# A change to a kernel

A Trainium2 kernel in Tile for eight cores. Each change is traced through the code before it is run; then its result is given, and at the end why.

## The inputs

From the reference program:

~~~python
D_MODEL = 1024
BATCH = 1
SEQ = 512
DEPTH = 1
GRID_W = 64
HEAD_DIM = 64
NA_HEADS = 8
NA_WIN_H = 8
NA_WIN_W = 16
GQA_HEADS = 8
GQA_KV_HEADS = 2
Q_BLOCK = 128
ROPE_THETA = 10000.0
PEER_HEADS = 8
PEER_NKEYS = 128
PEER_EXPERTS = PEER_NKEYS * PEER_NKEYS
PEER_QDIM = 256
PEER_HALF = PEER_QDIM // 2
PEER_TOPK = 16
PEER_CHUNK = 128
EPS = 1e-6
NA_WIDTH = NA_HEADS * HEAD_DIM
GQA_Q_WIDTH = GQA_HEADS * HEAD_DIM
GQA_KV_WIDTH = GQA_KV_HEADS * HEAD_DIM
IN_SPLITS = (NA_WIDTH, NA_WIDTH, NA_WIDTH, GQA_Q_WIDTH, GQA_KV_WIDTH, GQA_KV_WIDTH, D_MODEL, D_MODEL)
IN_WIDTH = sum(IN_SPLITS)
IN_SPLIT_POINTS = tuple(int(p) for p in np.cumsum(IN_SPLITS)[:-1])
kernel_name = "hybrid_natten_gqa_peer_encoder"
_drawn_inputs = setup_float32
def setup_float32(seed: int = 0) -> dict:
    key = jax.random.key(0)
    ks = jax.random.split(key, 16)
    f32 = jnp.float32
    nrm = lambda k, shape, scale: jax.random.normal(k, shape, f32) * scale
    return {
        "x": nrm(ks[0], (BATCH, SEQ, D_MODEL), 1.0),
        "norm1_g": 1.0 + nrm(ks[1], (DEPTH, D_MODEL), 0.1),
        "w_in": nrm(ks[2], (DEPTH, D_MODEL, IN_WIDTH), D_MODEL ** -0.5),
        "na_rpb": nrm(ks[3], (DEPTH, NA_HEADS, 2 * NA_WIN_H - 1, 2 * NA_WIN_W - 1), 0.5),
        "gqa_q_norm_g": 1.0 + nrm(ks[4], (DEPTH, HEAD_DIM), 0.1),
        "gqa_k_norm_g": 1.0 + nrm(ks[5], (DEPTH, HEAD_DIM), 0.1),
        "w_proj_a": nrm(ks[6], (DEPTH, NA_WIDTH, D_MODEL), NA_WIDTH ** -0.5),
        "w_proj_b": nrm(ks[7], (DEPTH, GQA_Q_WIDTH, D_MODEL), GQA_Q_WIDTH ** -0.5),
        "w_out": nrm(ks[8], (DEPTH, D_MODEL, D_MODEL), D_MODEL ** -0.5),
        "norm2_g": 1.0 + nrm(ks[9], (DEPTH, D_MODEL), 0.1),
        "peer_w_q": nrm(ks[10], (DEPTH, D_MODEL, PEER_HEADS * PEER_QDIM), D_MODEL ** -0.5),
        "peer_sub_keys": nrm(ks[11], (DEPTH, PEER_HEADS, 2, PEER_NKEYS, PEER_HALF), PEER_HALF ** -0.5),
        "peer_u": nrm(ks[12], (DEPTH, PEER_EXPERTS, D_MODEL), D_MODEL ** -0.5),
        "peer_v": nrm(ks[13], (DEPTH, PEER_EXPERTS, D_MODEL), PEER_HEADS ** -0.5),
        "norm_f_g": 1.0 + nrm(ks[14], (D_MODEL,), 0.1),
    }
def setup_float32(seed=0):
    import zlib
    import numpy as np
    out = dict(_drawn_inputs(seed))
    spreads = {}
    factors = {'gqa_q_norm_g': 4.656, 'gqa_k_norm_g': 4.395}
    for name, (base, spread) in spreads.items():
        noise = np.random.default_rng([zlib.crc32(name.encode()), seed]).standard_normal(out[name].shape)
        drawn = base * np.exp(spread * noise) if base else spread * noise
        out[name] = jnp.asarray(drawn.astype(out[name].dtype))
    for name, factor in factors.items():
        out[name] = (out[name] * factor).astype(out[name].dtype)
    return out
def setup_inputs():
    return {k: jnp.asarray(v).astype(jnp.bfloat16) for k, v in setup_float32(0).items()}
~~~

## The kernel

This version passes the check below. Lines that stand in the diff are not repeated here, as marked.

~~~python
import numpy as np
import ml_dtypes
from concourse import mybir
import concourse.bass as bass
from concourse.kernels.custom_comms.mesh import tile_mesh_alltoall_device, tile_mesh_allgather_device
# ... lines 6 to 11 stand in the diff
OP = mybir.AluOpType
AX = mybir.AxisListType
NEG = -1e30
EPS = 1e-6
def input_shard_spec():
    return {
# ... lines 18 to 23 stand in the diff
    inv = 10000.0 ** (-np.arange(16, dtype=np.float32) / 16)
    t = np.arange(512)
    ang = np.stack([(t // 64)[:, None] * inv, (t % 64)[:, None] * inv], 1).astype(np.float32)
    cos, sin = np.cos(ang), np.sin(ang)
    c = np.stack([cos, cos], 2).reshape(512, 64)
    s = np.stack([-sin, sin], 2).reshape(512, 64)
    rope = np.stack([c, s], 1).reshape(4, 128, 2, 64).transpose(1, 2, 0, 3)
    q = np.arange(64)
    st = np.clip(q - 8, 0, 48)
    win = (q[None, :] >= st[:, None]) & (q[None, :] < st[:, None] + 16)
    msk = np.where(win, 0.0, NEG).astype(np.float32)
# ... lines 35 to 49 stand in the diff
        tc.sbuf_pool(name="sb", bufs=1) as sb,
# ... lines 51 to 57 stand in the diff
        base = {"k": 0, "t": K0, "u": K0 + 32768, "q": K0 + 65536, "w": K0 + 98304, "a": K0 + 131072}
        def mk(name, shape, dt, reg, at=None):
            n = int(np.prod(shape[1:])) * esz[dt]
            n = (n + 31) // 32 * 32
            if at is None:
                at = cur[reg]
                cur[reg] += n
            MX[reg] = max(MX.get(reg, (0, '')), (at + n, name))
            return sb.tile(shape, dt, name=name, tag=name, offset=base[reg] + at)
        def tp(name):
            return ps.tile([128, 1024], BF, name=name, tag="tp", bufs=2)
        def mm(name):
            return ps.tile([128, 512], F32, name=name, tag="mm", bufs=6)
        def bcast(ap, shape):
# ... lines 72 to 88 stand in the diff
        xT = mk("xT", [128, 8, 512], BF, "a")
        wr = mk("wr", [128, 8, 640], BF, "a")
        whi = mk("whi", [128, 8, 640], BF, "a")
        wlo = mk("wlo", [128, 8, 128], BF, "a")
        ropet = mk("ropet", [128, 2, 4, 64], F32, "a")
        gqk = mk("gqk", [128, 2, 64], BF, "a")
        ropeC = mk("ropeC", [128, 4, 2, 64], F32, "a")
        ropeS = mk("ropeS", [128, 4, 2, 64], F32, "a")
        T2 = mk("T2", [128, 14, 64], BF, "a")
# ... lines 98 to 179 stand in the diff
        qaT = mk("qaT", [64, 512], BF, "a")
        kaT = mk("kaT", [64, 512], BF, "a")
        send1 = mk("send1", [128, 8, 192], BF, "a")
        pq = mm("pqk")
        for n in range(8):
            T.matmul(pq[:], lhsT=whi[:, n, 0:128], rhs=xT[:, n, :], start=(n == 0), stop=(n == 7))
        V.scalar_tensor_tensor(qaT[:], pq[0:64, :], 0.125, Rb[0:64, :], OP.mult, OP.mult)
        V.tensor_tensor(kaT[:], pq[64:128, :], Rb[64:128, :], OP.mult)
        CS = [128, 4, 64]
        for j in range(2):
            P.tensor_tensor(ropeC[:, :, j, :], ropet[:, 0], gqk[:, j, :].unsqueeze(1).to_broadcast(CS), OP.mult)
            gsw = gqk[:, j, :].rearrange("p (s h i) -> p s h i", s=2, h=2)
            for h in range(2):
                for s in range(2):
                    P.tensor_tensor(
                        ropeS[:, :, j, s * 32 + h * 16:s * 32 + h * 16 + 16],
                        ropet[:, 1, :, s * 32 + h * 16:s * 32 + h * 16 + 16],
                        gsw[:, s, 1 - h, :].unsqueeze(1).to_broadcast([128, 4, 16]), OP.mult)
        AO = 0
        sq32 = mk("sq32", [128, 8, 64], F32, "a", at=AO)
        qn = mk("qn", [128, 8, 64], F32, "a", at=AO + 2048)
        t1 = mk("t1", [128, 8, 64], F32, "a", at=AO + 4096)
        t2 = mk("t2", [128, 8, 64], F32, "a", at=AO + 6144)
        ms = mk("ms", [128, 4, 2], F32, "k")
        r2 = mk("r2", [128, 4], F32, "k")
        qkv = qk32[:].rearrange("p a j d -> p (a j) d")
        V.tensor_tensor(sq32[:], qkv, qkv, OP.mult)
# ... lines 207 to 214 stand in the diff
        qv = qn[:].rearrange("p b (s h i) -> p (b s) h i", s=2, h=2)
        sv = ropeS[:].rearrange("p a j (s h i) -> p (a j s) h i", s=2, h=2)
        tv = t2[:].rearrange("p b (s h i) -> p (b s) h i", s=2, h=2)
        for h in range(2):
            P.tensor_tensor(tv[:, :, h, :], qv[:, :, 1 - h, :], sv[:, :, h, :], OP.mult)
        V.tensor_tensor(t1[:], t1[:], t2[:], OP.add)
        r32 = t1[:].rearrange("p (a j) d -> p a j d", j=2)
        X1 = mk("X1", [128, 4, 2, 64], BF, "a")
        X2 = mk("X2", [128, 4, 2, 64], BF, "a")
        X3 = mk("X3", [128, 4, 64], BF, "a")
        V.tensor_copy(X1[:, :, 0, :], r32[:, :, 0, :])
        V.tensor_copy(X2[:, :, 0, :], r32[:, :, 1, :])
        S.copy(X2[:, :, 1, :], r32[:, :, 1, :])
        V.tensor_tensor(X1[:, :, 1, :], r32[:, :, 0, :], X1[:, :, 0, :], OP.subtract)
        V.tensor_tensor(X3[:], r32[:, :, 1, :], X2[:, :, 0, :], OP.subtract)
        X1T = mk("X1T", [128, 512], BF, "a")
        X2T = mk("X2T", [128, 512], BF, "a")
        X3T = mk("X3T", [64, 512], BF, "a")
        tx = tp("tx")
        ty = tp("ty")
        for a in range(4):
            T.transpose(tx[:, a * 128:(a + 1) * 128], X1[:, a].rearrange("p j d -> p (j d)"), ident)
            T.transpose(tx[:, 512 + a * 128:512 + (a + 1) * 128], X2[:, a].rearrange("p j d -> p (j d)"), ident)
            T.transpose(ty[0:64, a * 128:(a + 1) * 128], X3[:, a], ident)
        V.tensor_copy(X1T[:], tx[:, 0:512])
        S.copy(X2T[:], tx[:, 512:1024])
        V.tensor_copy(X3T[:], ty[0:64, 0:512])
        V.tensor_tensor(T2[:], T2[:], wmask.unsqueeze(1).to_broadcast([128, 14, 64]), OP.add)
        T2f = T2[:].rearrange("p x w -> p (x w)")
        for gi in range(2):
            pg = mm(f"pg{gi}")
            for n in range(8):
                T.matmul(pg[:], lhsT=whi[:, n, 384 + gi * 128:512 + gi * 128], rhs=xT[:, n, :], start=(n == 0), stop=(n == 7))
            gt = mk(f"gt{gi}", [128, 512], F32, "a", at=(24576, dgo)[gi])
            V.tensor_tensor(gt[:], pg[:], Rb[:], OP.mult)
            S.activation(send1[:, :, 64 + gi * 64:128 + gi * 64], gt[:].rearrange("p (s t) -> p s t", s=8), ACT.Tanh, scale=0.5)
        Pm = [mk(f"Pm{i}", [128, 4, 512], BF, "a", at=16384 + i * 4096) for i in range(2)]
        PT = [mk(f"PT{i}", [128, 4, 4, 128], BF, "a", at=8192 + i * 4096) for i in range(2)]
        nmx = mk("nmx", [128, 2, 4], F32, "k")
        nms = mk("nms", [128, 2, 4], F32, "k")
        sm = mk("sm", [128, 4, 2], F32, "k")
        py = mm("py")
        for at in range(2):
            for j in range(4):
                sp = mm(f"s{at}{j}")
                js = slice(j * 128, (j + 1) * 128)
                if at == 0:
                    T.matmul(sp[:], lhsT=qaT[:, js], rhs=kaT[:], start=True, stop=False)
                    T.matmul(sp[:], lhsT=ident, rhs=T2f[:, (6 - 2 * j) * 64:(14 - 2 * j) * 64], start=False, stop=True)
                else:
                    T.matmul(sp[:], lhsT=X1T[:, js], rhs=X2T[:], start=True, stop=False)
                    T.matmul(sp[:], lhsT=X1T[0:64, js], rhs=X3T[:], start=False, stop=True)
                sc = 1.0 if at == 0 else 0.125
                V.tensor_reduce(nmx[:, at, j:j + 1], sp[:], AX.X, OP.max)
                V.tensor_scalar(nms[:, at, j:j + 1], nmx[:, at, j:j + 1], -sc, None, OP.mult)
                S.activation(Pm[at][:, j, :], sp[:], ACT.Exp, bias=nms[:, at, j:j + 1], scale=sc, accum_out=sm[:, j, at:at + 1])
            for jj in range(2):
                t = tp(f"pt{at}{jj}")
                for j in range(2):
                    for k in range(4):
                        T.transpose(t[:, (j * 4 + k) * 128:(j * 4 + k + 1) * 128], Pm[at][:, 2 * jj + j, k * 128:(k + 1) * 128], ident)
                (V.tensor_copy if jj == 0 else S.copy)(PT[at][:, 2 * jj:2 * jj + 2].rearrange("p j k q -> p (j k q)"), t[:])
            for j in range(4):
                for k in range(4):
                    T.matmul(py[:, j * 128 + at * 64:j * 128 + at * 64 + 64], lhsT=PT[at][:, j, k, :], rhs=Vt[:, k, at * 64:at * 64 + 64], start=(k == 0), stop=(k == 3))
        V.reciprocal(sm[:], sm[:])
        yn = mk("yn", [128, 4, 128], BF, "a", at=26624)
        V.tensor_tensor(yn[:].rearrange("p j (a d) -> p (j a) d", a=2), py[:].rearrange("p (b d) -> p b d", d=64),
                        sm[:].rearrange("p j a -> p (j a)").unsqueeze(2).to_broadcast([128, 8, 64]), OP.mult)
        t = tp("yt")
        for j in range(4):
            T.transpose(t[:, j * 128:(j + 1) * 128], yn[:, j, :], ident)
        V.tensor_copy(send1[:, :, 0:64], t[:, 0:512].rearrange("p (s t) -> p s t", s=8))
        recv1 = mk("recv1", [128, 8, 192], BF, "a", at=4096)
        tile_mesh_alltoall_device(tc, recv1[:], send1[:], replica_groups=ALL)
        t = tp("xo")
# ... lines 291 to 308 stand in the diff
        m2 = mk("m2", [128, 512], F32, "a")
        mT = mk("mT", [128, 8, 64], BF, "a")
        pa, pb = mm("pa"), mm("pb")
        for n in range(8):
            for r in range(8):
                for pz, lo in ((pa, 0), (pb, 64)):
                    T.matmul(pz[:, n * 64:(n + 1) * 64], lhsT=wab[lo:lo + 64, r, n * 128:(n + 1) * 128], rhs=recv1[lo:lo + 64, r, 0:64], start=(r == 0), stop=(r == 7))
        V.scalar_tensor_tensor(m1[:].rearrange("p (r t) -> p r t", r=8), recv1[:, :, 64:128], 1.0, pa[:].rearrange("p (r t) -> p r t", r=8), OP.add, OP.mult)
        V.scalar_tensor_tensor(m2[:].rearrange("p (r t) -> p r t", r=8), recv1[:, :, 128:192], 1.0, pb[:].rearrange("p (r t) -> p r t", r=8), OP.add, OP.mult)
        V.tensor_tensor(mT[:].rearrange("p r t -> p (r t)"), m1[:], m2[:], OP.add)
        px = mm("px")
        for n in range(8):
            for k in range(8):
                T.matmul(px[:, n * 64:(n + 1) * 64], lhsT=wout[:, k, n * 128:(n + 1) * 128], rhs=mT[:, k, :], start=(k == 0), stop=(k == 7))
        x1f = x1T[:].rearrange("p n t -> p (n t)")
        V.scalar_tensor_tensor(x1f, px[:], 0.5, xownT[:].rearrange("p n t -> p (n t)"), OP.mult, OP.add)
# ... lines 325 to 435 stand in the diff
            d = rtt[ch]
            sh = [128, 128, 32]
            V.tensor_tensor(Aoh[:], iotaF[:], d["idx"][:, 0, :].unsqueeze(1).to_broadcast(sh), OP.is_equal)
            V.tensor_tensor(Boh[:], iotaF[:], d["idx"][:, 1, :].unsqueeze(1).to_broadcast(sh), OP.is_equal)
            V.tensor_tensor(Boh[:], Boh[:], d["idx"][:, 2, :].unsqueeze(1).to_broadcast(sh), OP.mult)
            for b in range(8):
                pg = mm(f"pG{ch}{b}")
                for k in range(4):
                    tt = b * 4 + k
                    T.matmul(pg[:, k * 128:(k + 1) * 128], lhsT=Boh[:, :, tt], rhs=Aoh[:, :, tt], start=True, stop=True)
                (V.tensor_copy if b % 4 == 3 else S.copy)(
                    gs[ch][:].rearrange("p s i t -> p (s i) t")[:, :, b * 4:(b + 1) * 4], pg[:].rearrange("p (t i) -> p i t", t=4))
            tile_mesh_alltoall_device(tc, gr[ch][:].rearrange("p r i t -> p r (i t)"), gs[ch][:].rearrange("p s i t -> p s (i t)"), replica_groups=ALL)
        def act_tiles(lo, hi):
            for i in range(lo, hi):
                pz = mm(f"pact{i}")
                for n in range(8):
                    T.matmul(pz[:].rearrange("p (r t) -> p r t", r=8), lhsT=uT[:, n, i * 128:(i + 1) * 128], rhs=xg[:, :, n, :], start=(n == 0), stop=(n == 7))
                S.activation(act[:, i, :], pz[:], ACT.Gelu)
# ... lines 455 to 463 stand in the diff
        hid = [mk("hid0", [128, 16, 256], BF, "a", at=24576), hid1]
        orv = [mk(f"orv{c}", [128, 8, 256], BF, "a", at=24576 + 8192 + c * 4096) for c in range(2)]
        yl = [mk(f"yl{c}", [128, 8, 32], BF, "a", at=c * 512) for c in range(2)]
        fin = []
        for c in range(2):
# ... lines 469 to 475 stand in the diff
            h = hid[ch]
            for q in range(4):
                V.tensor_tensor(
                    h[:, q * 4:q * 4 + 4, :].rearrange("p i (r t) -> p i r t", r=8),
                    act[:, q * 4:q * 4 + 4, :].rearrange("p i (r t) -> p i r t", r=8)[:, :, :, ch * 32:(ch + 1) * 32],
                    gr[ch][:, :, q * 4:q * 4 + 4, :].rearrange("p r i t -> p i r t"), OP.mult)
            for n2 in range(4):
                po = mm(f"po{ch}{n2}")
# ... lines 484 to 490 stand in the diff
        def finish(ch):
            f = fin[ch]
            ts = slice(ch * 32, (ch + 1) * 32)
            pr = mm(f"pred{ch}")
            for r in range(8):
# ... lines 496 to 507 stand in the diff
                q, nn = n // 2, n % 2
                T.transpose(t[q * 32:(q + 1) * 32, nn * 128:(nn + 1) * 128], yl[ch][:, n, :], ident, tile_position=(0, q * 32))
            V.tensor_copy(f["ys"][:], t[:, 0:256])
            tile_mesh_allgather_device(tc, yr[ch][:], f["ys"][:], "R P F -> S P R F", replica_groups=ALL)
            ov = outs[0][0].rearrange("(r c t) (q f) -> c q t r f", c=2, t=32, q=4)
            for q in range(4):
                nc.sync.dma_start(out=ov[ch, q], in_=yr[ch][q * 32:(q + 1) * 32])
        experts(0)
        experts(1)
        finish(0)
        finish(1)
~~~

## The check

Each version is built for the chip and then run in the instruction-level simulator with its race detector on. The run must end, and the outputs must be finite and agree with the reference within bounds. A version can fail by a data race, a semaphore race, a deadlock, NaN or inf, wrong values, a read of memory that it has not written, or a refusal by the build. The simulator fills memory that was never written with NaN and refuses most reads of bytes that still belong to an earlier tile. Tile gives a tile its slot at its first write; tiles of one tag take their slots in the order in which the code first writes them, while other ready work may be reordered; a deadlock over slots is found when the kernel is built.

## Change 1, to the kernel above

~~~diff
--- before.py
+++ after.py
@@ -6,6 +6,8 @@
 BF = mybir.dt.bfloat16
 F32 = mybir.dt.float32
 U32 = mybir.dt.uint32
+I32 = mybir.dt.int32
+SYNC = mybir.DependencyInfo(mybir.DependencyClass.Sync, mybir.DependencyReason.DATA)
 ALL = [list(range(8))]
 A8 = ("core_a", "core_b", "hbm")
 ACT = mybir.ActivationFunctionType
@@ -18,6 +20,8 @@
         "peer_u": (None, A8, None),
         "peer_v": (None, A8, None),
         "na_rpb": (None, A8, None, None),
+        "peer_w_q": (None, None, A8),
+        "peer_sub_keys": (None, A8, None, None, None),
     }
 def _tables():
     bf = ml_dtypes.bfloat16
@@ -35,15 +39,13 @@
     msk = np.concatenate([msk, msk], 0)
     iota = np.broadcast_to(np.arange(128, dtype=np.float32), (128, 128))
     cb = np.concatenate([np.eye(128, dtype=np.float32), np.ones((128, 128), np.float32), iota, msk], 1)
-    cf = np.concatenate([np.eye(128, dtype=np.float32), np.ones((128, 128), np.float32)], 1)
-    return np.ascontiguousarray(rope, dtype=np.float32), cb.astype(bf), np.ascontiguousarray(cf)
+    return np.ascontiguousarray(rope, dtype=np.float32), cb.astype(bf)
 def kernel(tc, ins, outs):
     nc = tc.nc
     V, S, T, P = nc.vector, nc.scalar, nc.tensor, nc.gpsimd
-    rope_np, cb_np, cf_np = _tables()
+    rope_np, cb_np = _tables()
     rope_d = nc.inline_tensor(rope_np, name="ropetab")
     cb_d = nc.inline_tensor(cb_np, name="cbtab")
-    cf_d = nc.inline_tensor(cf_np, name="cftab")
     pid = nc.sync.partition_id()
     kvo = (pid // 4) * 64
     with (
@@ -51,7 +53,7 @@
         tc.psum_pool(name="ps", bufs=1) as ps,
         tc.tile_pool(name="dr", bufs=1, space=bass.MemoryType.DRAM) as dr,
     ):
-        esz = {BF: 2, F32: 4, U32: 4}
+        esz = {BF: 2, F32: 4, U32: 4, I32: 4}
         MX = {}
         cur = {"k": 0, "a": 0, "w": 0, "q": 0, "u": 0}
         K0 = 16384
@@ -72,17 +74,15 @@
             return ap.to_broadcast(shape)
         cb = mk("cb", [128, 448], BF, "k")
         ident, ones, iota, wmask = cb[:, 0:128], cb[:, 128:256], cb[:, 256:384], cb[:, 384:448]
-        cf = mk("cf", [128, 256], F32, "k")
-        identf, onesf = cf[:, 0:128], cf[:, 128:256]
-        g1 = mk("g1", [128, 8], BF, "k")
-        g2 = mk("g2", [128, 8], BF, "k")
-        gf = mk("gf", [128, 8], BF, "k")
-        g1f = mk("g1f", [128, 8], F32, "k")
-        g2f = mk("g2f", [128, 8], F32, "k")
-        gff = mk("gff", [128, 8], F32, "k")
-        halfm = mk("halfm", [128, 64], F32, "k")
-        keys = mk("keys", [128, 16, 128], BF, "k")
-        KT = mk("KT", [128, 16, 128], BF, "k")
+        identf = mk("identf", [128, 128], F32, "k")
+        onesf = mk("onesf", [128, 128], F32, "k")
+        gro = mk("gro", [24, 128], BF, "k")
+        gcol = mk("gcol", [128, 24], F32, "k")
+        g1f, g2f, gff = gcol[:, 0:8], gcol[:, 8:16], gcol[:, 16:24]
+        iou = mk("iou", [128, 128], U32, "k")
+        code = mk("code", [128, 80], U32, "k")
+        keys = mk("keys", [128, 2, 128], BF, "k")
+        KT = mk("KT", [128, 2, 128], BF, "k")
         x1T = mk("x1T", [128, 8, 64], F32, "k")
         xownT = mk("xownT", [128, 8, 64], BF, "k")
         x = mk("x", [128, 4, 1024], BF, "a")
@@ -98,82 +98,103 @@
         zrow = mk("zrow", [128, 128], BF, "a")
         xin = ins["x"][0].rearrange("(a p) d -> p a d", p=128)
         w_in = ins["w_in"][0].rearrange("(n p) c -> p n c", p=128)
-        for a in range(4):
-            nc.sync.dma_start(out=x[:, a, :], in_=xin[:, a, :])
+        for a in range(2):
+            nc.sync.dma_start(out=x[:, 2 * a:2 * a + 2, :], in_=xin[:, 2 * a:2 * a + 2, :])
         nc.scalar.dma_start(out=cb[:], in_=cb_d[:, :])
-        nc.scalar.dma_start(out=cf[:], in_=cf_d[:, :])
-        nc.scalar.dma_start(out=g1[:], in_=ins["norm1_g"][0].rearrange("(n p) -> p n", p=128), allow_slow_non_contiguous=True)
-        for off, src in ((256, pid * 64 + 1536), (320, kvo + 2048), (192, kvo + 2176), (128, pid * 64 + 1024), (0, pid * 64), (64, pid * 64 + 512)):
-            nc.sync.dma_start(out=wr[:, :, off:off + 64], in_=w_in[:, :, bass.ds(src, 64)])
-        for off, src in ((384, pid * 128 + 2304), (512, pid * 128 + 3328)):
-            nc.sync.dma_start(out=wr[:, :, off:off + 128], in_=w_in[:, :, bass.ds(src, 128)])
+        for j, g in enumerate((ins["norm1_g"][0], ins["norm2_g"][0], ins["norm_f_g"])):
+            nc.scalar.dma_start(out=gro[j * 8:j * 8 + 8, :], in_=g.rearrange("(n p) -> n p", p=128))
+        P.memset(zrow[0:15, :], NEG)
+        nc.scalar.dma_start(out=zrow[0:15, 48:79], in_=ins["na_rpb"][0, 0])
+        nc.sync.dma_start(out=wr[:, :, 192:256], in_=w_in[:, :, bass.ds(pid * 64 + 1536, 64)])
+        for j in range(2):
+            nc.sync.dma_start(out=wr[:, :, 256 + 64 * j:320 + 64 * j], in_=w_in[:, :, bass.ds(kvo + 2048 + 128 * j, 64)])
+        for j in (2, 0, 1):
+            nc.sync.dma_start(out=wr[:, :, 64 * j:64 * j + 64], in_=w_in[:, :, bass.ds(pid * 64 + 512 * j, 64)])
+        zd = dr.tile([15, 8192], BF, name="zd")
+        nc.scalar.dma_start(out=zd[:, :].rearrange("x (r s) -> x r s", s=128), in_=zrow[0:15, :].unsqueeze(1).to_broadcast([15, 64, 128]))
         nc.scalar.dma_start(out=ropet[:], in_=rope_d[:, :, :, :])
         nc.scalar.dma_start(out=gqk[:, 0, :], in_=ins["gqa_q_norm_g"][0:1, :].to_broadcast([128, 64]))
         nc.scalar.dma_start(out=gqk[:, 1, :], in_=ins["gqa_k_norm_g"][0:1, :].to_broadcast([128, 64]))
-        P.memset(zrow[0:15, :], NEG)
-        nc.scalar.dma_start(out=zrow[0:15, 48:79], in_=ins["na_rpb"][0, 0])
-        zd = dr.tile([15, 8192], BF, name="zd")
-        nc.scalar.dma_start(out=zd[:, :].rearrange("x (r s) -> x r s", s=128), in_=zrow[0:15, :].unsqueeze(1).to_broadcast([15, 64, 128]))
         for rr in range(2):
             nc.scalar.dma_start(
                 out=T2[64 * rr:64 * rr + 64, :, :],
                 in_=zd[1 - rr:15 - rr, 63:8191].rearrange("x (c s) -> c x s", s=127)[:, :, 0:64],
             )
-        xown = mk("xown", [64, 1024], BF, "k", at=cur["k"])
-        cur["k"] += 2048
-        nc.sync.dma_start(out=xown[:], in_=ins["x"][0, bass.ds(pid * 64, 64), :])
-        nc.scalar.dma_start(out=g2[:], in_=ins["norm2_g"][0].rearrange("(n p) -> p n", p=128), allow_slow_non_contiguous=True)
-        nc.scalar.dma_start(out=gf[:], in_=ins["norm_f_g"].rearrange("(n p) -> p n", p=128), allow_slow_non_contiguous=True)
-        nc.sync.dma_start(out=keys[:], in_=ins["peer_sub_keys"][0].rearrange("h p n c -> n (h p) c"))
+        for j in range(2):
+            wlast = nc.sync.dma_start(out=wr[:, :, 384 + 128 * j:512 + 128 * j], in_=w_in[:, :, bass.ds(pid * 128 + 2304 + 1024 * j, 128)])
+        xown = mk("xown", [64, 1024], BF, "k")
         wab = mk("wab", [128, 8, 1024], BF, "w")
         wout = mk("wout", [128, 8, 1024], BF, "w")
-        nc.sync.dma_start(out=wab[0:64], in_=ins["w_proj_a"][0].rearrange("(r p) d -> p r d", p=64))
-        nc.sync.dma_start(out=wab[64:128], in_=ins["w_proj_b"][0].rearrange("(r p) d -> p r d", p=64))
-        nc.sync.dma_start(out=wout[:], in_=ins["w_out"][0].rearrange("(n p) d -> p n d", p=128))
         u_in = ins["peer_u"][0].rearrange("(i p) d -> p i d", p=128)
         v_in = ins["peer_v"][0].rearrange("(i p) d -> p i d", p=128)
-        un = [mk(f"un{i}", [128, 1024], BF, "u") for i in range(16)]
-        wq = mk("wq", [128, 8, 2048], BF, "q")
-        wq_in = ins["peer_w_q"][0].rearrange("(n p) c -> p n c", p=128)
-        for i in range(16):
-            nc.sync.dma_start(out=un[i][:], in_=u_in[:, i, :])
-        for n in range(8):
-            nc.sync.dma_start(out=wq[:, n, :], in_=wq_in[:, n, :])
-        V.tensor_copy(g1f[:], g1[:])
-        V.memset(halfm[:], -0.5)
+        un = [mk(f"un{i}", [128, 4, 1024], BF, "u") for i in range(4)]
+        wq = mk("wq", [128, 8, 256], BF, "q")
+        def late_loads(after):
+            first = nc.sync.dma_start(out=xown[:], in_=ins["x"][0, bass.ds(pid * 64, 64), :])
+            tc.add_manual_dep(first.ins, after.ins.name, SYNC, reason="load order")
+            nc.sync.dma_start(out=wab[0:64], in_=ins["w_proj_a"][0].rearrange("(r p) d -> p r d", p=64))
+            nc.sync.dma_start(out=wab[64:128], in_=ins["w_proj_b"][0].rearrange("(r p) d -> p r d", p=64))
+            nc.sync.dma_start(out=wout[:], in_=ins["w_out"][0].rearrange("(n p) d -> p n d", p=128))
+            nc.sync.dma_start(out=keys[:], in_=ins["peer_sub_keys"][0, 0].rearrange("p n c -> n p c"))
+            nc.sync.dma_start(out=wq[:], in_=ins["peer_w_q"][0].rearrange("(n p) c -> p n c", p=128))
+            for i in range(4):
+                nc.sync.dma_start(out=un[i][:], in_=u_in[:, 4 * i:4 * i + 4, :])
+        P.iota(iou[:], [[1, 128]], base=0, channel_multiplier=0)
+        P.iota(code[:, 0:64], [[16, 8], [1, 8]], base=0, channel_multiplier=0)
+        P.iota(code[:, 64:72], [[1, 8]], base=8, channel_multiplier=0)
+        P.iota(code[:, 72:80], [[16, 8]], base=128, channel_multiplier=0)
+        V.memset(onesf[:], 1.0)
+        V.tensor_copy(identf[:], ident)
+        def rsqrt(y, v, tmp):
+            yi, ti = y.bitcast(I32), tmp.bitcast(U32)
+            V.tensor_scalar(ti, v.bitcast(U32), 1, None, OP.logical_shift_right)
+            V.tensor_scalar(yi, tmp.bitcast(I32), -1.0, float(0x5F3759DF), OP.mult, OP.add)
+            for _ in range(3):
+                V.tensor_tensor(tmp, y, y, OP.mult)
+                V.scalar_tensor_tensor(tmp, tmp, -0.5, v, OP.mult, OP.mult)
+                V.scalar_tensor_tensor(y, tmp, 1.5, y, OP.add, OP.mult)
         Ta = base["a"]
         ssq = mk("ssq", [128, 4], F32, "k")
         sqj = mk("sqj", [128, 1024], BF, "a", at=26624)
         for a in range(4):
             S.activation(sqj[:], x[:, a, :], ACT.Square, accum_out=ssq[:, a:a + 1])
         rstd = mk("rstd", [128, 4], F32, "k")
-        V.tensor_scalar(rstd[:], ssq[:], 1.0 / 1024, EPS, OP.mult, OP.add)
-        P.tensor_tensor(rstd[:], rstd[:], halfm[:, 0:4], OP.pow)
+        vv = mk("vv", [128, 8], F32, "k")
+        vt_ = mk("vt_", [128, 8], F32, "k")
+        V.tensor_scalar(vv[:, 0:4], ssq[:], 1.0 / 1024, EPS, OP.mult, OP.add)
+        rsqrt(rstd[:], vv[:, 0:4], vt_[:, 0:4])
+        gtp = tp("gtp")
+        T.transpose(gtp[:, 0:24], gro[:], ident[0:24, 0:24])
+        V.tensor_copy(gcol[:], gtp[:, 0:24])
         for a in range(4):
             t = tp(f"xt{a}")
             for n in range(8):
                 T.transpose(t[:, n * 128:(n + 1) * 128], x[:, a, n * 128:(n + 1) * 128], ident)
             (V.tensor_copy if a % 2 == 0 else S.copy)(xT[:, :, a * 128:(a + 1) * 128], t[:].rearrange("p (n t) -> p n t", n=8))
         for n in range(8):
-            V.tensor_scalar(whi[:, n, :], wr[:, n, :], g1f[:, n:n + 1], None, OP.mult)
-        for n in range(8):
-            V.scalar_tensor_tensor(wlo[:, n, :], wr[:, n, 256:384], g1f[:, n:n + 1], whi[:, n, 256:384], OP.mult, OP.subtract)
+            V.tensor_scalar(whi[:, n, 192:384], wr[:, n, 192:384], g1f[:, n:n + 1], None, OP.mult)
+            V.scalar_tensor_tensor(wlo[:, n, :], wr[:, n, 192:320], g1f[:, n:n + 1], whi[:, n, 192:320], OP.mult, OP.subtract)
+        for n in range(8):
+            V.tensor_scalar(whi[:, n, 0:192], wr[:, n, 0:192], g1f[:, n:n + 1], None, OP.mult)
+        for n in range(8):
+            wscale = V.tensor_scalar(whi[:, n, 384:640], wr[:, n, 384:640], g1f[:, n:n + 1], None, OP.mult)
+        late_loads(wscale)
         dgo = cur["a"]
         dg = mk("dg", [128, 4, 128], F32, "a")
         Rb = mk("Rb", [128, 512], F32, "a")
         rbp = mm("rbp")
         for a in range(4):
-            V.tensor_scalar(dg[:, a, :], identf, rstd[:, a:a + 1], None, OP.mult)
-            T.matmul(rbp[:, a * 128:(a + 1) * 128], lhsT=onesf, rhs=dg[:, a, :], start=True, stop=True)
+            V.tensor_scalar(dg[:, a, :], identf[:], rstd[:, a:a + 1], None, OP.mult)
+            T.matmul(rbp[:, a * 128:(a + 1) * 128], lhsT=onesf[:], rhs=dg[:, a, :], start=True, stop=True)
         S.copy(Rb[:], rbp[:])
         Vt = mk("Vt", [128, 4, 128], BF, "a")
         qk32 = mk("qk32", [128, 4, 2, 64], F32, "a")
         for a in range(4):
             pp = mm(f"nat{a}")
             for n in range(8):
-                T.matmul(pp[:, 0:128], lhsT=xT[:, n, a * 128:(a + 1) * 128], rhs=whi[:, n, 128:256], start=(n == 0), stop=(n == 7))
-            for n in range(8):
-                T.matmul(pp[:, 128:256], lhsT=xT[:, n, a * 128:(a + 1) * 128], rhs=whi[:, n, 256:384], start=(n == 0), stop=False)
+                T.matmul(pp[:, 0:128].rearrange("p (a b) -> p a b", b=64), lhsT=xT[:, n, a * 128:(a + 1) * 128], rhs=whi[:, n, 128:512].rearrange("p (a b) -> p a b", b=192)[:, :, 0:64], start=(n == 0), stop=(n == 7))
+            for n in range(8):
+                T.matmul(pp[:, 128:256], lhsT=xT[:, n, a * 128:(a + 1) * 128], rhs=whi[:, n, 192:320], start=(n == 0), stop=False)
                 T.matmul(pp[:, 128:256], lhsT=xT[:, n, a * 128:(a + 1) * 128], rhs=wlo[:, n, :], start=False, stop=(n == 7))
             S.activation(Vt[:, a, :], pp[:, 0:128], ACT.Copy, scale=rstd[:, a:a + 1])
             V.tensor_copy(qk32[:, a], pp[:, 128:256].rearrange("p (a d) -> p a d", a=2))
@@ -207,8 +228,8 @@
         V.tensor_reduce(ms[:].rearrange("p a j -> p (a j)"), sq32[:], AX.X, OP.add)
         V.scalar_tensor_tensor(r2[:], rstd[:], 1.0 / 64, rstd[:], OP.mult, OP.mult)
         V.tensor_tensor(ms[:], ms[:], r2[:].unsqueeze(2).to_broadcast([128, 4, 2]), OP.mult)
-        V.tensor_scalar(ms[:], ms[:], EPS, None, OP.add)
-        P.tensor_tensor(ms[:], ms[:], halfm[:, 0:8].rearrange("p (a j) -> p a j", j=2), OP.pow)
+        V.tensor_scalar(vv[:], ms[:].rearrange("p a j -> p (a j)"), EPS, None, OP.add)
+        rsqrt(ms[:].rearrange("p a j -> p (a j)"), vv[:], vt_[:])
         V.tensor_tensor(ms[:], ms[:], rstd[:].unsqueeze(2).to_broadcast([128, 4, 2]), OP.mult)
         V.tensor_tensor(qn[:], qkv, ms[:].rearrange("p a j -> p (a j)").unsqueeze(2).to_broadcast([128, 8, 64]), OP.mult)
         V.tensor_tensor(t1[:], qn[:], ropeC[:].rearrange("p a j d -> p (a j) d"), OP.mult)
@@ -291,18 +312,15 @@
         for n in range(8):
             T.transpose(t[:, n * 64:(n + 1) * 64], xown[:, n * 128:(n + 1) * 128], ident[0:64, 0:64])
         V.tensor_copy(xownT[:].rearrange("p n t -> p (n t)"), t[:, 0:512])
-        for kk in range(2):
-            t = tp(f"kt{kk}")
-            for k in range(8):
-                T.transpose(t[:, k * 128:(k + 1) * 128], keys[:, kk * 8 + k, :], ident)
-            S.copy(KT[:, kk * 8:kk * 8 + 8].rearrange("p k n -> p (k n)"), t[:])
-        V.tensor_copy(g2f[:], g2[:])
-        V.tensor_copy(gff[:], gf[:])
+        t = tp("kt")
+        for k in range(2):
+            T.transpose(t[:, k * 128:(k + 1) * 128], keys[:, k, :], ident)
+        S.copy(KT[:].rearrange("p k n -> p (k n)"), t[:, 0:256])
         uT = sb.tile([128, 8, 2048], BF, name="uT", tag="uT", offset=base["t"])
         def u_tile(i):
             t = tp(f"ut{i}")
             for n in range(8):
-                T.transpose(t[:, n * 128:(n + 1) * 128], un[i][:, n * 128:(n + 1) * 128], ident)
+                T.transpose(t[:, n * 128:(n + 1) * 128], un[i // 4][:, i % 4, n * 128:(n + 1) * 128], ident)
             S.copy(uT[:, :, i * 128:(i + 1) * 128], t[:].rearrange("p (n e) -> p n e", n=8))
         cur["a"] = 40960
         m1 = mk("m1", [128, 512], F32, "a")
@@ -325,111 +343,111 @@
         sqb = mk("sqb", [128, 8, 64], BF, "a")
         S.activation(sqb[:].rearrange("p n t -> p (n t)"), x1f, ACT.Square)
         x1g = mk("x1g", [128, 8, 64], F32, "a")
-        V.tensor_tensor(x1g[:], x1T[:], g2f[:].unsqueeze(2).to_broadcast([128, 8, 64]), OP.mult)
+        V.tensor_tensor(x1g[:], x1T[:], g2f.unsqueeze(2).to_broadcast([128, 8, 64]), OP.mult)
         pss = mm("pss")
         for n in range(8):
             T.matmul(pss[:, 0:64], lhsT=ones, rhs=sqb[:, n, :], start=(n == 0), stop=(n == 7))
         rs2 = mk("rs2", [128, 64], F32, "a")
-        V.tensor_scalar(rs2[:], pss[:, 0:64], 1.0 / 1024, EPS, OP.mult, OP.add)
-        P.tensor_tensor(rs2[:], rs2[:], halfm[:], OP.pow)
+        rv = mk("rv", [128, 64], F32, "a")
+        rt_ = mk("rt_", [128, 64], F32, "a")
+        V.tensor_scalar(rv[:], pss[:, 0:64], 1.0 / 1024, EPS, OP.mult, OP.add)
+        rsqrt(rs2[:], rv[:], rt_[:])
         x1nT = mk("x1nT", [128, 8, 64], BF, "a")
         V.tensor_tensor(x1nT[:], x1g[:], rs2[:].unsqueeze(1).to_broadcast([128, 8, 64]), OP.mult)
         xg = mk("xg", [128, 8, 8, 64], BF, "a", at=0)
         tile_mesh_allgather_device(tc, xg[:].rearrange("p r n t -> p r (n t)"), x1nT[:].rearrange("p n t -> p (n t)"), "R P F -> S P R F", replica_groups=ALL)
         for i in range(16):
             u_tile(i)
-        qT = mk("qT", [128, 16, 64], BF, "a")
-        for hf in range(2):
-            pqq = mm(f"pq{hf}")
-            for k in range(8):
-                for n in range(8):
-                    hp = hf * 8 + k
-                    T.matmul(pqq[:, k * 64:(k + 1) * 64], lhsT=wq[:, n, hp * 128:(hp + 1) * 128], rhs=x1nT[:, n, :], start=(n == 0), stop=(n == 7))
-            (V.tensor_copy if hf == 0 else S.copy)(qT[:, hf * 8:hf * 8 + 8].rearrange("p k t -> p (k t)"), pqq[:])
+        qT = mk("qT", [128, 2, 512], BF, "a")
+        for p in range(2):
+            pqq = mm(f"pq{p}")
+            for n in range(8):
+                T.matmul(pqq[:].rearrange("p (r t) -> p r t", r=8), lhsT=wq[:, n, p * 128:(p + 1) * 128], rhs=xg[:, :, n, :], start=(n == 0), stop=(n == 7))
+            (V.tensor_copy if p == 0 else S.copy)(qT[:, p, :], pqq[:])
         act = mk("act", [128, 16, 512], BF, "a", at=8192)
-        cur["a"] = 8192 + 16384
-        a_lim = 40960
         iotaF = mk("iotaF", [128, 128, 32], BF, "w", at=0)
         Aoh = mk("Aoh", [128, 128, 32], BF, "w", at=8192)
         Boh = mk("Boh", [128, 128, 32], BF, "w", at=16384)
         hid1 = mk("hid1", [128, 16, 256], BF, "w", at=24576)
         P.tensor_copy(iotaF[:], iota.unsqueeze(2).to_broadcast([128, 128, 32]))
-        ebase = mk("ebase", [128, 32], F32, "k")
-        V.memset(ebase[:], float(np.e))
-        gsend, grecv = [], []
         def rt(name, shape, dt):
             return mk(name, shape, dt, "a")
+        a_lim = 40960
+        a_c = cur["a"]
         cur["a"] = 24576
         rtt = {}
         for ch in range(2):
             rtt[ch] = dict(
-                sc=rt(f"sc{ch}", [128, 4, 128], F32), tmp=rt(f"tmp{ch}", [128, 4, 128], F32),
-                cand=rt(f"cand{ch}", [128, 2, 256], F32), cand2=rt(f"candb{ch}", [128, 2, 256], F32),
+                sc=rt(f"sc{ch}", [128, 4, 128], U32), tmp=rt(f"tmp{ch}", [128, 4, 128], F32),
+                cand=rt(f"cand{ch}", [128, 2, 80], F32), candp=rt(f"candp{ch}", [128, 2, 80], U32), cand2=rt(f"candb{ch}", [128, 80], F32),
             )
         assert cur["a"] <= a_lim
-        cur["a"] = 40960 + 2048 + 2048 + 1024 + 1024 + 2048 + 256 + 1024 + 2048
+        cur["a"] = a_c
         for ch in range(2):
             rtt[ch].update(
-                v16=rt(f"v16{ch}", [128, 4, 16], F32), i16=rt(f"i16{ch}", [128, 4, 16], U32), if16=rt(f"if16{ch}", [128, 2, 2, 16], BF),
-                bs=rt(f"bs{ch}", [128, 2, 16], F32), bp=rt(f"bp{ch}", [128, 2, 16], U32), ab=rt(f"ab{ch}", [128, 2, 32], U32),
-                abf=rt(f"abf{ch}", [128, 2, 32], BF), oh=rt(f"oh{ch}", [128, 32, 16], BF), pr=rt(f"pr{ch}", [128, 32, 16], BF),
-                ijg=rt(f"ijg{ch}", [128, 3, 32], BF), dif=rt(f"dif{ch}", [128, 2, 16], F32), z=rt(f"z{ch}", [128, 2], F32),
-                ijf=rt(f"ijf{ch}", [128, 2, 32], F32), idx=rt(f"idx{ch}", [128, 3, 32], BF),
+                v16=rt(f"v16{ch}", [128, 4, 16], F32), i16=rt(f"i16{ch}", [128, 4, 16], U32), if16=rt(f"if16{ch}", [128, 4, 16], BF),
+                bs=rt(f"bs{ch}", [128, 2, 16], F32), ab=rt(f"ab{ch}", [128, 2, 2, 16], U32),
+                abf=rt(f"abf{ch}", [128, 4, 16], BF), oh=rt(f"oh{ch}", [128, 64, 16], BF), pr=rt(f"pr{ch}", [128, 64, 16], BF),
+                ij=rt(f"ij{ch}", [128, 4, 16], BF), gg=rt(f"gg{ch}", [128, 2, 16], BF), dif=rt(f"dif{ch}", [128, 2, 16], F32),
+                th=rt(f"th{ch}", [128, 2, 16], F32), dn=rt(f"dn{ch}", [128, 2, 16], F32), z=rt(f"z{ch}", [128, 2], F32),
+                snd=rt(f"snd{ch}", [16, 8, 3, 32], BF), idx=rt(f"idx{ch}", [128, 3, 32], BF),
             )
         osend = [mk(f"osend{ch}", [128, 8, 8, 32], BF, "q", at=ch * 8192) for ch in range(2)]
         def routing(ch):
             d = rtt[ch]
             psc = mm(f"psc{ch}")
-            for hq in range(4):
-                for hg in range(2):
-                    for p in range(2):
-                        hp = (hg * 4 + hq) * 2 + p
-                        g = hg * 2 + p
-                        T.matmul(psc[hq * 32:(hq + 1) * 32, g * 128:(g + 1) * 128], lhsT=qT[:, hp, ch * 32:(ch + 1) * 32], rhs=KT[:, hp, :], start=True, stop=True, tile_position=(0, hq * 32))
-            S.copy(d["sc"][:].rearrange("p g n -> p (g n)"), psc[:])
+            for m in range(2):
+                for p in range(2):
+                    g = m * 2 + p
+                    T.matmul(psc[:, g * 128:(g + 1) * 128], lhsT=qT[:, p, :].rearrange("p (r t) -> p r t", r=8)[:, m * 4:m * 4 + 4, ch * 32:(ch + 1) * 32], rhs=KT[:, p, :], start=True, stop=True)
+            V.scalar_tensor_tensor(d["sc"][:], psc[:].bitcast(U32).rearrange("p (g n) -> p g n", g=4), 0xFFFFFF80,
+                                   iou[:].unsqueeze(1).to_broadcast([128, 4, 128]), OP.bitwise_and, OP.bitwise_or)
+            scf = d["sc"][:].bitcast(F32)
+            v = d["v16"]
             for g in range(4):
-                sc, v = d["sc"][:, g, :], d["v16"]
-                V.max(v[:, g, 0:8], sc)
-                V.max_index(d["i16"][:, g, 0:8], v[:, g, 0:8], sc)
-                V.match_replace(d["tmp"][:, g, :], v[:, g, 0:8], sc, -3e38)
+                V.max(v[:, g, 0:8], scf[:, g, :])
+                V.match_replace(d["tmp"][:, g, :], v[:, g, 0:8], scf[:, g, :], -3e38)
                 V.max(v[:, g, 8:16], d["tmp"][:, g, :])
-                V.max_index(d["i16"][:, g, 8:16], v[:, g, 8:16], d["tmp"][:, g, :])
-            v4 = d["v16"][:].rearrange("p (h q) k -> p h q k", q=2)
-            for hg in range(2):
-                V.tensor_tensor(
-                    d["cand"][:, hg].rearrange("p (a b) -> p a b", a=16),
-                    v4[:, hg, 0, :].unsqueeze(2).to_broadcast([128, 16, 16]),
-                    v4[:, hg, 1, :].unsqueeze(1).to_broadcast([128, 16, 16]), OP.add)
-            for hg in range(2):
-                cd, bs, bp = d["cand"][:, hg, :], d["bs"], d["bp"]
-                V.max(bs[:, hg, 0:8], cd)
-                V.max_index(bp[:, hg, 0:8], bs[:, hg, 0:8], cd)
-                V.match_replace(d["cand2"][:, hg, :], bs[:, hg, 0:8], cd, -3e38)
-                V.max(bs[:, hg, 8:16], d["cand2"][:, hg, :])
-                V.max_index(bp[:, hg, 8:16], bs[:, hg, 8:16], d["cand2"][:, hg, :])
-            V.tensor_tensor(d["dif"][:], d["bs"][:], d["bs"][:, :, 0:1].to_broadcast([128, 2, 16]), OP.subtract)
-            P.tensor_tensor(d["dif"][:].rearrange("p h k -> p (h k)"), ebase[:], d["dif"][:].rearrange("p h k -> p (h k)"), OP.pow)
-            bpf = d["bp"][:].rearrange("p h k -> p (h k)")
-            V.tensor_scalar(d["ab"][:, 0, :], bpf, 4, None, OP.logical_shift_right)
-            V.tensor_scalar(d["ab"][:, 1, :], bpf, 15, None, OP.bitwise_and)
-            V.tensor_copy(d["abf"][:], d["ab"][:])
-            V.tensor_copy(d["if16"][:].rearrange("p h q k -> p (h q) k"), d["i16"][:])
-            for q in range(2):
-                V.tensor_tensor(d["oh"][:], d["abf"][:, q, :].unsqueeze(2).to_broadcast([128, 32, 16]), iota[:, 0:16].unsqueeze(1).to_broadcast([128, 32, 16]), OP.is_equal)
-                V.tensor_tensor(
-                    d["pr"][:].rearrange("p (h k) a -> p h k a", h=2), d["oh"][:].rearrange("p (h k) a -> p h k a", h=2),
-                    d["if16"][:, :, q, :].unsqueeze(2).to_broadcast([128, 2, 16, 16]), OP.mult)
-                V.tensor_reduce(d["ijf"][:, q, :], d["pr"][:], AX.X, OP.add)
-            V.tensor_copy(d["ijg"][:, 0:2, :], d["ijf"][:])
-            V.tensor_reduce(d["z"][:], d["dif"][:], AX.X, OP.add)
+            V.tensor_scalar(d["i16"][:], v[:].bitcast(U32), 127, None, OP.bitwise_and)
+            V.tensor_copy(d["if16"][:], d["i16"][:])
+            v4 = v[:].rearrange("p (m q) k -> p m q k", q=2)
+            cd = d["cand"]
+            for m in range(2):
+                V.tensor_tensor(cd[:, m, 0:64].rearrange("p (a b) -> p a b", a=8),
+                                v4[:, m, 0, 0:8].unsqueeze(2).to_broadcast([128, 8, 8]), v4[:, m, 1, 0:8].unsqueeze(1).to_broadcast([128, 8, 8]), OP.add)
+            V.tensor_tensor(cd[:, :, 64:72], v4[:, :, 1, 8:16], v4[:, :, 0, 0:1].to_broadcast([128, 2, 8]), OP.add)
+            V.tensor_tensor(cd[:, :, 72:80], v4[:, :, 0, 8:16], v4[:, :, 1, 0:1].to_broadcast([128, 2, 8]), OP.add)
+            V.scalar_tensor_tensor(d["candp"][:], cd[:].bitcast(U32), 0xFFFFFF00, code[:].unsqueeze(1).to_broadcast([128, 2, 80]), OP.bitwise_and, OP.bitwise_or)
+            cpf = d["candp"][:].bitcast(F32)
+            bs = d["bs"]
+            for m in range(2):
+                V.max(bs[:, m, 0:8], cpf[:, m, :])
+                V.match_replace(d["cand2"][:], bs[:, m, 0:8], cpf[:, m, :], -3e38)
+                V.max(bs[:, m, 8:16], d["cand2"][:])
+            V.tensor_tensor(d["dif"][:], bs[:], bs[:, :, 0:1].to_broadcast([128, 2, 16]), OP.subtract)
+            S.activation(d["th"][:], d["dif"][:], ACT.Tanh, scale=0.5)
+            bu = bs[:].bitcast(U32)
+            V.tensor_scalar(d["ab"][:, :, 0, :], bu, 4, 15, OP.logical_shift_right, OP.bitwise_and)
+            V.tensor_scalar(d["ab"][:, :, 1, :], bu, 15, None, OP.bitwise_and)
+            V.tensor_copy(d["abf"][:], d["ab"][:].rearrange("p m q k -> p (m q) k"))
+            V.tensor_tensor(d["oh"][:], d["abf"][:].rearrange("p g k -> p (g k)").unsqueeze(2).to_broadcast([128, 64, 16]), iota[:, 0:16].unsqueeze(1).to_broadcast([128, 64, 16]), OP.is_equal)
+            V.tensor_tensor(d["pr"][:].rearrange("p (g k) a -> p g k a", g=4), d["oh"][:].rearrange("p (g k) a -> p g k a", g=4),
+                            d["if16"][:].unsqueeze(2).to_broadcast([128, 4, 16, 16]), OP.mult)
+            with nc.allow_low_precision("exact integers below 128"):
+                V.tensor_reduce(d["ij"][:].rearrange("p g k -> p (g k)"), d["pr"][:], AX.X, OP.add)
+            V.tensor_scalar(d["dn"][:], d["th"][:], -1.0, 1.0, OP.mult, OP.add)
+            V.reciprocal(d["dn"][:], d["dn"][:])
+            V.scalar_tensor_tensor(d["th"][:], d["th"][:], 1.0, d["dn"][:], OP.add, OP.mult)
+            V.tensor_reduce(d["z"][:], d["th"][:], AX.X, OP.add)
             V.reciprocal(d["z"][:], d["z"][:])
-            V.tensor_tensor(d["ijg"][:, 2, :].rearrange("p (h k) -> p h k", h=2), d["dif"][:], d["z"][:].unsqueeze(2).to_broadcast([128, 2, 16]), OP.mult)
+            V.tensor_tensor(d["gg"][:], d["th"][:], d["z"][:].unsqueeze(2).to_broadcast([128, 2, 16]), OP.mult)
             t = tp(f"ix{ch}")
             for q in range(3):
-                T.transpose(t[0:32, q * 128:(q + 1) * 128], d["ijg"][:, q, :], ident)
-            for hq in range(4):
-                (V.tensor_copy if hq % 2 == 0 else S.copy)(
-                    d["idx"][hq * 32:(hq + 1) * 32], t[0:32, 0:384].rearrange("p (q c) -> p q c", q=3)[:, :, hq * 32:(hq + 1) * 32])
+                for m in range(2):
+                    src = d["gg"][:, m, :] if q == 2 else d["ij"][:, m * 2 + q, :]
+                    T.transpose(t[0:16, (q * 2 + m) * 128:(q * 2 + m + 1) * 128], src, ident)
+            V.tensor_copy(d["snd"][:], t[0:16, 0:768].rearrange("p (q s t) -> p s q t", q=3, s=8))
+            tile_mesh_alltoall_device(tc, d["idx"][:].rearrange("p q t -> p (q t)"), d["snd"][:].rearrange("p s q t -> p s (q t)"), "R k S f -> S (R k) f", replica_groups=ALL)
         gs = [mk(f"gsend{c}", [128, 8, 16, 32], BF, "q", at=c * 8192) for c in range(2)]
         gr = [mk(f"grecv{c}", [128, 8, 16, 32], BF, "q", at=16384 + c * 8192) for c in range(2)]
         def build(ch):
@@ -455,9 +473,9 @@
         routing(0)
         act_tiles(0, 16)
         cur["u"] = 0
-        vt = [mk(f"vt{i}", [128, 1024], BF, "u") for i in range(16)]
-        for i in range(16):
-            nc.sync.dma_start(out=vt[i][:], in_=v_in[:, i, :])
+        vt = [mk(f"vt{i}", [128, 4, 1024], BF, "u") for i in range(4)]
+        for i in range(4):
+            nc.sync.dma_start(out=vt[i][:], in_=v_in[:, 4 * i:4 * i + 4, :])
         build(0)
         routing(1)
         build(1)
@@ -469,7 +487,8 @@
             fin.append(dict(
                 x2=mk(f"x2{c}", [128, 8, 32], F32, "a", at=1024 + c * 4096), sq=mk(f"fsq{c}", [128, 8, 32], BF, "a", at=2048 + c * 4096),
                 rs=mk(f"frs{c}", [128, 32], F32, "a", at=2560 + c * 4096), ys=mk(f"ys{c}", [128, 256], BF, "a", at=2688 + c * 4096),
-                x2g=mk(f"x2g{c}", [128, 8, 32], F32, "a", at=3200 + c * 4096 + 0),
+                x2g=mk(f"x2g{c}", [128, 8, 32], F32, "a", at=3200 + c * 4096), rv=mk(f"frv{c}", [128, 32], F32, "a", at=4224 + c * 4096),
+                rt=mk(f"frt{c}", [128, 32], F32, "a", at=4352 + c * 4096),
             ))
         yr = [mk(f"yr{c}", [128, 8, 256], BF, "a", at=8192 + 2048 + c * 4096) for c in range(2)]
         def experts(ch):
@@ -484,7 +503,7 @@
                 for nn in range(2):
                     n = n2 * 2 + nn
                     for i in range(16):
-                        T.matmul(po[:, nn * 256:(nn + 1) * 256], lhsT=vt[i][:, n * 128:(n + 1) * 128], rhs=h[:, i, :], start=(i == 0), stop=(i == 15))
+                        T.matmul(po[:, nn * 256:(nn + 1) * 256], lhsT=vt[i // 4][:, i % 4, n * 128:(n + 1) * 128], rhs=h[:, i, :], start=(i == 0), stop=(i == 15))
                 (V.tensor_copy if n2 % 2 == 0 else S.copy)(
                     osend[ch][:, :, n2 * 2:n2 * 2 + 2, :], po[:].rearrange("p (n s t) -> p s n t", n=2, s=8))
             tile_mesh_alltoall_device(tc, orv[ch][:], osend[ch][:].rearrange("p s n t -> p s (n t)"), replica_groups=ALL)
@@ -496,12 +515,12 @@
                 T.matmul(pr[:, 0:256], lhsT=ident, rhs=orv[ch][:, r, :], start=(r == 0), stop=(r == 7))
             V.tensor_tensor(f["x2"][:], pr[:, 0:256].rearrange("p (n t) -> p n t", n=8), x1T[:, :, ts], OP.add)
             S.activation(f["sq"][:], f["x2"][:], ACT.Square)
-            V.tensor_tensor(f["x2g"][:], f["x2"][:], gff[:].unsqueeze(2).to_broadcast([128, 8, 32]), OP.mult)
+            V.tensor_tensor(f["x2g"][:], f["x2"][:], gff.unsqueeze(2).to_broadcast([128, 8, 32]), OP.mult)
             p2 = mm(f"pf{ch}")
             for n in range(8):
                 T.matmul(p2[:, 0:32], lhsT=ones, rhs=f["sq"][:, n, :], start=(n == 0), stop=(n == 7))
-            V.tensor_scalar(f["rs"][:], p2[:, 0:32], 1.0 / 1024, EPS, OP.mult, OP.add)
-            P.tensor_tensor(f["rs"][:], f["rs"][:], halfm[:, 0:32], OP.pow)
+            V.tensor_scalar(f["rv"][:], p2[:, 0:32], 1.0 / 1024, EPS, OP.mult, OP.add)
+            rsqrt(f["rs"][:], f["rv"][:], f["rt"][:])
             V.tensor_tensor(yl[ch][:], f["x2g"][:], f["rs"][:].unsqueeze(1).to_broadcast([128, 8, 32]), OP.mult)
             t = tp(f"yt{ch}")
             for n in range(8):
~~~

### Trace

1. The hunks in order.
 - I32 and SYNC are added; `peer_w_q` and `peer_sub_keys` become sharded, one head per core; the `cf` table goes.
 - `identf`, `onesf`, `gro`, `gcol`, `iou` and `code` are new in "k"; `keys`/`KT` shrink to two blocks.
 - Loads are merged and reordered; `wr` columns keep q 0:64, k 64:128, v 128:192, then 192:256 from 1536, 256:320 from kvo+2048, 320:384 from kvo+2176.
 - `late_loads` hangs on a manual Sync dependency.
 - `rsqrt` by bit trick and Newton replaces GpSimd pow at five places.
 - `wlo` and the `nat` matmuls change columns.
 - Routing goes per head over all tokens, with index packing in mantissas, a tanh-based exp, and a new all-to-all.
 - `un`/`vt` are merged into four tiles each; the final norm gains `rv`/`rt`.

2. Columns. `whi[:, n, 192:320]` is GQA q plus k, and `wlo` takes the same 128 columns. V must be NA v at 128:192 and GQA v at 320:384. `whi[:, n, 128:512].rearrange("p (a b) -> p a b", b=192)[:, :, 0:64]` has a=0 giving 128:192 and a=1 giving 320:384. This matches. `whi` 0:192, 192:384 and 384:640 cover all 640 columns. The `pp[:, 0:128]` group ends before the next group's start clears the bank's bits; the Trainium skill's PSUM page says that such a clear leaves data in place, so the closed group survives.

3. Norm weights. `gro` rows 0:8, 8:16 and 16:24 are written by three DMAs before the transpose `gtp[:, 0:24]`; in [24,128], identity [24,24], out [128,24]. `tp` tiles are BF, matching. `gcol[p, n] = g[n*128+p]`, as before. `identf` and `onesf` are written on Vector before use.

4. `rsqrt`. Does the integer step keep its value? `logical_shift_right` by 1 goes U32 to U32. Then `tmp.bitcast(I32)` times -1.0 plus 0x5F3759DF is computed in fp32: the VectorE page says that integer operands are converted and are exact only below 2^24. The magnitude is near 2^29 to 2^30, rounding by about 64 units of the mantissa's last place, a relative change near 1e-5. That only alters a seed already wrong by 3%. Three Newton steps: 3.4e-2, 1.8e-3, 4.7e-6, then rounding level. `tmp=y*y`, `(tmp*-0.5)*v`, `(tmp+1.5)*y` is the right step. Output to I32 is converted from a positive fp32 near 1.6e9 - 0.53e9, within int32. The value is sound.

5. Aliases in `rsqrt`. For `ms`: `vv[:]` has 8 columns, `ms` viewed as 8, `vt_` 8. `rstd` uses `vv[:, 0:4]` earlier; Tile orders the reuse. `rv`, `rt_` lie after `rs2` in "a", with 256 bytes each. After `cur["a"]=40960`, m1 2048, m2 2048, mT 1024, sqb 1024, x1g 2048, rs2/rv/rt_ 768, x1nT 1024, qT 2048: ends at 52992. The old hard-coded cursor is replaced by `a_c`, so no routing tile overlaps qT.

6. Size of "a". From 52992, per chunk: v16 256, i16 256, if16 128, bs 128, ab 256, abf 128, oh 2048, pr 2048, ij 128, gg 64, dif 128, th 128, dn 128, z 32, snd 8*3*32*2=1536, idx 192: 7584. Two make 15168, ending at 68160. Base "a" is K0+131072=147456, so 215616 bytes, against a usable 208 KiB = 212992 if the carveout is inside; the tiles start from their own offsets, and K0=16384 is the room for "k". Is the sum over? The old version: cursor 40960+11520=52480, per chunk v16 256, i16 256, if16 128, bs 128, bp 128, ab 256, abf 128, oh 1024, pr 1024, ijg 192, dif 128, z 32, ijf 256, idx 192: 4128; two make 8256, ending at 60736. But early "a" tiles go far higher: x 8192, xT 8192, wr 10240, whi 10240, wlo 2048, ropet 2048, gqk 256, ropeC and ropeS 2048 each, T2 1792, zrow 256: 47360, if these are all. Then dg 2048, Rb 2048, Vt 1024, qk32 2048, qaT, kaT 1024 each, send1 3072: 59648; X1, X2 1024 each, X3 512, X1T to X3T 3072: 65280. So the passing code already reaches about 65280, and the new top is 68160, 2880 above.

7. Bytes against the limit. 147456+68160 = 215616. The SBUF page gives 224 KiB = 229376 active and a 16 KiB scratch, leaving 212992. The passing top is 147456+65280 = 212736, just 256 below. Would 215616 exceed it? Step 6 must be checked: is the cursor at the routing tiles really 52992? `xg` at 0 and `act` at 8192 use `at` and do not move it; `m1` starts at 40960. m1 [128,512] F32 2048 → 43008, m2 45056, mT 46080, sqb 47104, x1g 49152, rs2 49408, rv 49664, rt_ 49920, x1nT 50944, qT [128,2,512] BF 2048 → 52992. The old constant sums 2048+2048+1024+1024+2048+256+1024+2048=11520, agreeing less the 512 for rv and rt_.

8. Per-chunk sizes again. v16: 64 F32 = 256. i16 256. if16 64 BF = 128. bs 32 F32 = 128. ab 2*2*16 U32 = 256. abf 128. oh 64*16*2 = 2048; pr 2048. ij 128. gg 32 BF = 64. dif, th, dn 128 each. z 8 padded to 32. snd [16,8,3,32] BF = 1536. idx 192. Sum: 7584. Two chunks give 15168 and 52992+15168 = 68160. The figure stands. Each `rt(...)` advances `cur["a"]`, since `at` is None. `snd` on 16 partitions still costs its 1536 bytes on every partition it may use, as the bytes are per partition. The only assert, `cur["a"] <= a_lim`, checks the first group (24576 plus two times 5696 = 35968), not this one.

9. Does any lower base apply? `base["a"]` is K0+131072 with K0 16384 unchanged, and `sb.tile(..., offset=base[reg] + at)` places tiles literally. The "a" region so has 212992-147456 = 65536 bytes. The last tile, `idx1`, covers 215424 to 215616, beyond 212992 by 2624 bytes. `snd1` straddles or passes that line too: it covers 213888 to 215424. The old early top 65280 fits with 256 to spare, consistent with that bound.

10. Routing values. Low seven bits of scores hold the index; 64+8+8 candidates cover every pair with (a+1)(b+1) up to 16, so the top 16 is complete. `code` gives a*16+b: 8..15 and 128..240 for the edges, in the order of the `cand` writes. `(1+t)/(1-t)` with t=tanh(d/2) is exp(d). Wrong values are not seen here.

11. Layout of the exchange. Partition 32r+t with m gives destination s=4m+r; `(q s t)` with 768 = 3*8*32 matches. The receive `S (R k) f` gives 128 rows of 96, as `idx` needs. `act`, `Aoh` and `gs` sites are unchanged.

12. Orders. `late_loads` is called after `wscale`, which needs only `wr`, loaded by earlier DMAs; the dependency points forward only, so no cycle. `un` slots and `vt` reuse "u" after the transposes, whose release Tile tracks. `P.iota` writes U32 in SBUF, legal for GpSimd. `psc[:].bitcast(U32)` is a single PSUM input of a Vector operation, legal by the PSUM page.

13. Weighing. Values, column maps and ordering close. The fault met first is space: the routing scratch ends 2624 bytes past the 208 KiB that the SBUF page leaves, and allocation precedes any run. The page's figure is approximate, which leaves some doubt. The forecast is a refusal by the build for lack of space.

Verdict before the run: the build refuses it (chance of passing: 36 in 100).

### Result

The version was refused by the build.

~~~text
AssertionError: matmul: the stationary operand (lhsT) lowers to [[1024, 128], [64, 4], [1, 32]], which must be a [K, M] pattern with exactly one free dimension (got 3 dims including the partition dim); slice or rearrange lhsT so its free dims merge (the compiler back end: "RHS AP can only have one free dimension")
~~~

## Trying a fix

The message refuses a stationary operand with partition pair [1024, 128] and two free pairs, [64, 4] and [1, 32]. It comes from `psc`: `qT` rows hold 2 * 512 = 1024 elements, and the lhsT takes 32 of the 64 tokens of each of four cores. Steps of 64 with runs of 32 cannot merge. The change to all-token scoring set this off; the former lhsT was one run of 32. Each (chunk, half) needs 128 evenly spaced columns in core-then-token order, which step 11 assumes for destination s = 4m + r. Only `routing` reads `qT`, so the copy out of `pqq` can write it chunk first, without another tile or pass. Column ch * 256 + (4m + r) * 32 + t then serves one slice. The other printed lhsT operands have one free dimension.

~~~diff
--- before.py
+++ after.py
@@ -364,5 +364,5 @@
             for n in range(8):
                 T.matmul(pqq[:].rearrange("p (r t) -> p r t", r=8), lhsT=wq[:, n, p * 128:(p + 1) * 128], rhs=xg[:, :, n, :], start=(n == 0), stop=(n == 7))
-            (V.tensor_copy if p == 0 else S.copy)(qT[:, p, :], pqq[:])
+            (V.tensor_copy if p == 0 else S.copy)(qT[:, p, :].rearrange("p (c r t) -> p r c t", c=2, r=8), pqq[:].rearrange("p (r c t) -> p r c t", r=8, c=2))
         act = mk("act", [128, 16, 512], BF, "a", at=8192)
         iotaF = mk("iotaF", [128, 128, 32], BF, "w", at=0)
@@ -400,5 +400,5 @@
                 for p in range(2):
                     g = m * 2 + p
-                    T.matmul(psc[:, g * 128:(g + 1) * 128], lhsT=qT[:, p, :].rearrange("p (r t) -> p r t", r=8)[:, m * 4:m * 4 + 4, ch * 32:(ch + 1) * 32], rhs=KT[:, p, :], start=True, stop=True)
+                    T.matmul(psc[:, g * 128:(g + 1) * 128], lhsT=qT[:, p, ch * 256 + m * 128:ch * 256 + (m + 1) * 128], rhs=KT[:, p, :], start=True, stop=True)
             V.scalar_tensor_tensor(d["sc"][:], psc[:].bitcast(U32).rearrange("p (g n) -> p g n", g=4), 0xFFFFFF80,
                                    iou[:].unsqueeze(1).to_broadcast([128, 4, 128]), OP.bitwise_and, OP.bitwise_or)
~~~

Each lhsT is now one step-1 run of 128, and its rows keep the order of cores and tokens that the exchange expects. The two copies gain a third free dimension, but read and write each element once. No byte is added. What the refusal hid is the larger risk: the integer immediates, the new exchange pattern, and the top of 215616 from step 9, although those tiles were already requested before this matmul was traced. A pass is somewhat likelier than not. Chance of passing: 64 in 100.

The patched version was refused by the build.

~~~text
ValueError: Not enough space for pool "sb" with 210.5625 kb per partition, max_allocated=0 in MemoryType.SB. There was 207.8740234375 kb per partition left
Pool allocated at kernel.py:52
~~~

### A second try, on top of the first

The lhsT fault is gone, and the space fault it hid, which steps 6 to 9 counted, now shows. Pool "sb" asks for 210.5625 kb, which is 215616 bytes; 207.8740234375 kb, about 212863, is left. The base 147456 plus 68160 gives that request, and the 68160 is 52992 plus two chunks of 7584. The new 64-row `oh` and `pr` of 2048 bytes each and `snd` of 1536 drive it. A repair within this group must take at least 2753 bytes from it. The first group is shorter: 24576 plus two times 5696 ends at 35968, under `a_lim` 40960. Both `pr` tiles fit there, ending at 40064. `pr` is chosen because only local Vector operations touch it, whereas `snd` feeds an exchange. The second group then ends at 64064, below the early top of 65280.

~~~diff
--- before.py
+++ after.py
@@ -381,4 +381,5 @@
                 sc=rt(f"sc{ch}", [128, 4, 128], U32), tmp=rt(f"tmp{ch}", [128, 4, 128], F32),
                 cand=rt(f"cand{ch}", [128, 2, 80], F32), candp=rt(f"candp{ch}", [128, 2, 80], U32), cand2=rt(f"candb{ch}", [128, 80], F32),
+                pr=rt(f"pr{ch}", [128, 64, 16], BF),
             )
         assert cur["a"] <= a_lim
@@ -388,5 +389,5 @@
                 v16=rt(f"v16{ch}", [128, 4, 16], F32), i16=rt(f"i16{ch}", [128, 4, 16], U32), if16=rt(f"if16{ch}", [128, 4, 16], BF),
                 bs=rt(f"bs{ch}", [128, 2, 16], F32), ab=rt(f"ab{ch}", [128, 2, 2, 16], U32),
-                abf=rt(f"abf{ch}", [128, 4, 16], BF), oh=rt(f"oh{ch}", [128, 64, 16], BF), pr=rt(f"pr{ch}", [128, 64, 16], BF),
+                abf=rt(f"abf{ch}", [128, 4, 16], BF), oh=rt(f"oh{ch}", [128, 64, 16], BF),
                 ij=rt(f"ij{ch}", [128, 4, 16], BF), gg=rt(f"gg{ch}", [128, 2, 16], BF), dif=rt(f"dif{ch}", [128, 2, 16], F32),
                 th=rt(f"th{ch}", [128, 2, 16], F32), dn=rt(f"dn{ch}", [128, 2, 16], F32), z=rt(f"z{ch}", [128, 2], F32),
~~~

The "a" top falls back to 65280, so the pool asks for 212736 bytes, 127 under what is left. `pr0` and `pr1` share bytes with `hid0` and `orv1`, but both are last read in `routing`, before `experts` writes those tiles, and Tile keeps that order. The `a_lim` assert holds with 896 bytes to spare. Still unseen are the simulated values, the packed indices and the race detector's view of the new exchange, so a pass is likely but not sure. Chance of passing: 72 in 100.

The patched version passed the check.

The patched version passed the check and was not run on a chip. The run shows the new column order to be legal and the request to fit. The patches cure both faults, for the check as for the program. They give up separate bytes for `pr`: `orv1` now also waits for `pr1`. Moving both `snd` tiles, 3072 bytes, would have sufficed too. "The two copies gain a third free dimension": each side was written with one before.

## Why change 1 failed

The deciding rule comes from the build's message: a stationary operand has exactly one free dimension. Dims of count one aside, free dims merge only if the outer step equals inner step times inner count. Before the change, `lhsT=qT[:, hp, ch * 32:(ch + 1) * 32]` kept that line legal.

The second refusal rests on another rule: a pool whose tiles are placed by offset needs bytes up to the end of its highest tile, however much room lies free below. The smaller routing tiles protected the version before the change: they ended at 60736, below the early tiles' 65280. The fixed cursor, 52480, was just the end of the old `qT` and saved no bytes there.

On a chip. The build refuses this version, so no program exists and nothing reaches a chip.

The trace in hindsight. Steps 6 to 9 found the second fault, not the one met first. Step 12's legality check passed over the new `lhsT`.

Step 13, "The fault met first is space": false, the matmul operand was refused first. Step 9, "beyond 212992 by 2624 bytes": the second run gives a lower bound, 212863 bytes, so the overrun is 2753, and step 7's "just 256 below" is 127. Step 1, "at five places": `rsqrt` is called at four; the fifth `OP.pow`, on `dif`, became `ACT.Tanh`. Step 12, "needs only `wr`": `wscale` also reads `g1f`, from `gro`.

The sum of 215616 bytes in steps 7 and 9 is borne out by the second refusal.

To carry over. When a change rewrites a matmul's stationary operand, write out its steps and counts: outside `perf_mode=DoubleRow` the free dims must merge into one, so, dims of count one aside, each outer step must equal inner step times inner count. A refusal met first can hide one found by another count, so keep that count open.
